# Start of the attention phase: spacing of the compressed-branch prologue against projection work, and the order of the first weighing step

A Trainium2 kernel in Tile, reviewed for correctness before it was run.

## The reference

~~~python
import jax, jax.numpy as jnp
from jax import lax
import numpy as np
D_MODEL = 2048
BATCH = 1
SEQ = 512
DEPTH = 1
PLE_DIM = 256
A_HEADS = 16
A_KV_GROUPS = 4
A_REP = A_HEADS // A_KV_GROUPS
HEAD_DIM = 64
A_WIDTH = A_HEADS * HEAD_DIM
A_KV_WIDTH = A_KV_GROUPS * HEAD_DIM
CMP_LEN = 32
CMP_STRIDE = 16
CMP_RATIO = CMP_LEN // CMP_STRIDE
SEL_BLOCK = 64
SEL_TOP_N = 16
WINDOW = 512
Q_BLOCK = 128
FORCE_BONUS = 1000.0
B_WIDTH = D_MODEL // 2
B_GROUPS = 8
B_GROUP_DIM = B_WIDTH // B_GROUPS
B_CHUNK = 128
N_BRANCHES = 2
NEG = -1e30
EPS = 1e-6
IN_SPLITS = [A_WIDTH,
             6 * A_KV_WIDTH,
             3 * A_HEADS,
             A_WIDTH,
             2 * B_WIDTH,
             B_WIDTH,
             N_BRANCHES * D_MODEL]
IN_WIDTH = int(sum(IN_SPLITS))
SPLIT_IDX = [int(c) for c in np.cumsum(IN_SPLITS)[:-1]]
kernel_name = "hybrid_nsa_gmlp_gated_block"
def rms_norm(x, g):
    xf = x.astype(jnp.float32)
    y = xf * lax.rsqrt(jnp.mean(xf * xf, axis=-1, keepdims=True) + EPS)
    return (y * g.astype(jnp.float32)).astype(x.dtype)
def layer_norm(x, g, b):
    xf = x.astype(jnp.float32)
    mu = jnp.mean(xf, axis=-1, keepdims=True)
    xc = xf - mu
    y = xc * lax.rsqrt(jnp.mean(xc * xc, axis=-1, keepdims=True) + EPS)
    return (y * g.astype(jnp.float32) + b.astype(jnp.float32)).astype(x.dtype)
def alibi_slopes():
    h = np.arange(1, A_HEADS + 1, dtype=np.float32)
    s = np.power(np.float32(2.0), -8.0 * h / A_HEADS).astype(np.float32)
    return jnp.asarray(s.reshape(A_KV_GROUPS, A_REP))
def compress(kv, pe, w1, w2):
    b, s, g, d = kv.shape
    ch = kv.reshape(b, s // CMP_STRIDE, CMP_STRIDE, g, d)
    nc = s // CMP_STRIDE - CMP_RATIO + 1
    blocks = jnp.concatenate([ch[:, r:nc + r] for r in range(CMP_RATIO)], axis=2)
    blocks = blocks + pe[None, None, :, None, :]
    hid = jax.nn.silu(jnp.einsum('bnlgd,lde->bnge', blocks, w1))
    return jnp.einsum('bnge,ef->bngf', hid, w2)
def nsa_attention(q, k_c, v_c, k_s, v_s, k_w, v_w, gate_logits,
                  pe_k, w1_k, w2_k, pe_v, w1_v, w2_v):
    b, s = q.shape[:2]
    q = q.reshape(b, s, A_KV_GROUPS, A_REP, HEAD_DIM)
    kc = compress(k_c, pe_k, w1_k, w2_k)
    vc = compress(v_c, pe_v, w1_v, w2_v)
    nc = kc.shape[1]
    c_end = jnp.arange(nc, dtype=jnp.int32) * CMP_STRIDE + (CMP_LEN - 1)
    ns = s // SEL_BLOCK
    n_top = min(SEL_TOP_N, ns)
    ci = np.arange(nc)[:, None]
    sj = np.arange(ns)[None, :]
    overlap = jnp.asarray(((CMP_STRIDE * ci < SEL_BLOCK * sj + SEL_BLOCK) &
                           (CMP_STRIDE * ci + CMP_LEN > SEL_BLOCK * sj)).astype(np.float32))
    kb = k_s.reshape(b, ns, SEL_BLOCK, A_KV_GROUPS, HEAD_DIM).transpose(0, 3, 1, 2, 4)
    vb = v_s.reshape(b, ns, SEL_BLOCK, A_KV_GROUPS, HEAD_DIM).transpose(0, 3, 1, 2, 4)
    kw = jnp.pad(k_w, ((0, 0), (WINDOW, 0), (0, 0), (0, 0)))
    vw = jnp.pad(v_w, ((0, 0), (WINDOW, 0), (0, 0), (0, 0)))
    slopes = alibi_slopes()
    gates = jax.nn.sigmoid(gate_logits.astype(jnp.float32)).reshape(b, s, 3, A_KV_GROUPS, A_REP)
    scale = HEAD_DIM ** -0.5
    gather = jax.vmap(jax.vmap(lambda blk, ix: blk[ix]))
    sel_off = jnp.arange(SEL_BLOCK, dtype=jnp.int32)
    win_off = jnp.arange(WINDOW + Q_BLOCK, dtype=jnp.int32)
    blk_ids = jnp.arange(ns, dtype=jnp.int32)
    def block_fn(i):
        q0 = i * Q_BLOCK
        qb = lax.dynamic_slice_in_dim(q, q0, Q_BLOCK, axis=1)
        gb = lax.dynamic_slice_in_dim(gates, q0, Q_BLOCK, axis=1)
        t = q0 + jnp.arange(Q_BLOCK, dtype=jnp.int32)
        dc = t[:, None] - c_end[None, :]
        vc_mask = dc >= 0
        sc = jnp.einsum('bqgrd,bngd->bgrqn', qb, kc).astype(jnp.float32) * scale
        sc = jnp.where(vc_mask, sc - slopes[:, :, None, None] * dc.astype(jnp.float32), NEG)
        p_c = jax.nn.softmax(sc, axis=-1) * vc_mask
        o_c = jnp.einsum('bgrqn,bngd->bqgrd', p_c.astype(vc.dtype), vc)
        imp = jnp.einsum('bgrqn,nj->bgqj', p_c, overlap)
        cur = t // SEL_BLOCK
        forced = ((blk_ids[None, :] == 0) | (blk_ids[None, :] == cur[:, None]) |
                  (blk_ids[None, :] == cur[:, None] - 1))
        causal = blk_ids[None, :] * SEL_BLOCK <= t[:, None]
        score = jnp.where(causal, imp + jnp.where(forced, FORCE_BONUS, 0.0), -1.0)
        _, idx = lax.top_k(score, n_top)
        ks = gather(kb, idx)
        vs = gather(vb, idx)
        pos = idx[..., None] * SEL_BLOCK + sel_off
        ds = (t[None, None, :, None, None] - pos)[:, :, None]
        ss = jnp.einsum('bqgrd,bgqnkd->bgrqnk', qb, ks).astype(jnp.float32) * scale
        ss = jnp.where(ds >= 0, ss - slopes[None, :, :, None, None, None] * ds.astype(jnp.float32), NEG)
        p_s = jax.nn.softmax(ss.reshape(b, A_KV_GROUPS, A_REP, Q_BLOCK, n_top * SEL_BLOCK), axis=-1)
        p_s = p_s.reshape(b, A_KV_GROUPS, A_REP, Q_BLOCK, n_top, SEL_BLOCK)
        o_s = jnp.einsum('bgrqnk,bgqnkd->bqgrd', p_s.astype(vs.dtype), vs)
        kwb = lax.dynamic_slice_in_dim(kw, q0, WINDOW + Q_BLOCK, axis=1)
        vwb = lax.dynamic_slice_in_dim(vw, q0, WINDOW + Q_BLOCK, axis=1)
        kp = q0 - WINDOW + win_off
        dw = t[:, None] - kp[None, :]
        vw_mask = (dw >= 0) & (dw < WINDOW) & (kp[None, :] >= 0)
        sw = jnp.einsum('bqgrd,bkgd->bgrqk', qb, kwb).astype(jnp.float32) * scale
        sw = jnp.where(vw_mask, sw - slopes[:, :, None, None] * dw.astype(jnp.float32), NEG)
        p_w = jax.nn.softmax(sw, axis=-1)
        o_w = jnp.einsum('bgrqk,bkgd->bqgrd', p_w.astype(vwb.dtype), vwb)
        o = (gb[:, :, 0, :, :, None] * o_c + gb[:, :, 1, :, :, None] * o_s +
             gb[:, :, 2, :, :, None] * o_w)
        return o.astype(q.dtype)
    out = lax.map(block_fn, jnp.arange(s // Q_BLOCK, dtype=jnp.int32))
    return out.transpose(1, 0, 2, 3, 4, 5).reshape(b, s, A_WIDTH)
def spatial_gating(uv, ln_g, ln_b, w_s, b_s):
    uv = jax.nn.gelu(uv)
    u, v = jnp.split(uv, 2, axis=-1)
    v = layer_norm(v, ln_g, ln_b)
    b, s, _ = v.shape
    v = v.reshape(b, s // B_CHUNK, B_CHUNK, B_GROUPS, B_GROUP_DIM)
    tril = jnp.tril(jnp.ones((B_CHUNK, B_CHUNK), dtype=w_s.dtype))
    sv = jnp.einsum('gts,bcsgd->bctgd', w_s * tril, v) + b_s.T[None, None, :, :, None]
    return u * sv.reshape(b, s, B_WIDTH)
def setup_inputs(seed: int = 0) -> dict:
    key = jax.random.key(seed)
    ks = jax.random.split(key, 24)
    f32 = jnp.float32
    nrm = lambda k, shape, sc: jax.random.normal(k, shape, f32) * sc
    L = DEPTH
    return {
        "x": nrm(ks[0], (BATCH, SEQ, D_MODEL), 1.0),
        "p": nrm(ks[1], (DEPTH, BATCH, SEQ, PLE_DIM), 1.0),
        "norm_g": 1.0 + nrm(ks[2], (L, D_MODEL), 0.05),
        "w_in": nrm(ks[3], (L, D_MODEL, IN_WIDTH), D_MODEL ** -0.5),
        "cmp_pe_k": nrm(ks[4], (L, CMP_LEN, HEAD_DIM), 0.1),
        "cmp_w1_k": nrm(ks[5], (L, CMP_LEN, HEAD_DIM, HEAD_DIM), (CMP_LEN * HEAD_DIM) ** -0.5),
        "cmp_w2_k": nrm(ks[6], (L, HEAD_DIM, HEAD_DIM), HEAD_DIM ** -0.5),
        "cmp_pe_v": nrm(ks[7], (L, CMP_LEN, HEAD_DIM), 0.1),
        "cmp_w1_v": nrm(ks[8], (L, CMP_LEN, HEAD_DIM, HEAD_DIM), (CMP_LEN * HEAD_DIM) ** -0.5),
        "cmp_w2_v": nrm(ks[9], (L, HEAD_DIM, HEAD_DIM), HEAD_DIM ** -0.5),
        "ln_v_g": 1.0 + nrm(ks[10], (L, B_WIDTH), 0.05),
        "ln_v_b": nrm(ks[11], (L, B_WIDTH), 0.02),
        "sgu_w": nrm(ks[12], (L, B_GROUPS, B_CHUNK, B_CHUNK), B_CHUNK ** -0.5),
        "sgu_b": 1.0 + nrm(ks[13], (L, B_GROUPS, B_CHUNK), 0.05),
        "w_up_a": nrm(ks[14], (L, A_WIDTH, D_MODEL), A_WIDTH ** -0.5),
        "w_up_b": nrm(ks[15], (L, B_WIDTH, D_MODEL), B_WIDTH ** -0.5),
        "w_out": nrm(ks[16], (L, D_MODEL, D_MODEL), D_MODEL ** -0.5),
        "w_ple": nrm(ks[17], (L, PLE_DIM, D_MODEL), PLE_DIM ** -0.5),
        "w_ple_gate": nrm(ks[18], (L, D_MODEL, D_MODEL), D_MODEL ** -0.5),
        "final_g": 1.0 + nrm(ks[19], (D_MODEL,), 0.05),
    }
def reference(x, p, norm_g, w_in, cmp_pe_k, cmp_w1_k, cmp_w2_k, cmp_pe_v, cmp_w1_v, cmp_w2_v,
              ln_v_g, ln_v_b, sgu_w, sgu_b, w_up_a, w_up_b, w_out, w_ple, w_ple_gate, final_g):
    b, s, _ = x.shape
    for l in range(DEPTH):
        h = rms_norm(x, norm_g[l])
        proj = h @ w_in[l]
        q, kv, g_logits, z_a, uv, z_b, merge_logits = jnp.split(proj, SPLIT_IDX, axis=-1)
        k_c, v_c, k_s, v_s, k_w, v_w = [t.reshape(b, s, A_KV_GROUPS, HEAD_DIM)
                                        for t in jnp.split(kv, 6, axis=-1)]
        o_a = nsa_attention(q, k_c, v_c, k_s, v_s, k_w, v_w, g_logits,
                            cmp_pe_k[l], cmp_w1_k[l], cmp_w2_k[l],
                            cmp_pe_v[l], cmp_w1_v[l], cmp_w2_v[l]) * jax.nn.silu(z_a)
        o_b = spatial_gating(uv, ln_v_g[l], ln_v_b[l], sgu_w[l], sgu_b[l]) * jax.nn.silu(z_b)
        g_a, g_b = jnp.split(jax.nn.sigmoid(merge_logits), 2, axis=-1)
        merged = g_a * (o_a @ w_up_a[l]) + g_b * (o_b @ w_up_b[l])
        x = x + merged @ w_out[l]
        x = x + jax.nn.sigmoid(x @ w_ple_gate[l]) * (p[l] @ w_ple[l])
    return rms_norm(x, final_g)
_drawn_inputs = setup_inputs
def setup_inputs(seed=0):
    import zlib
    import numpy as np
    out = dict(_drawn_inputs(seed))
    spreads = {}
    factors = {'norm_g': 2.693,
     'cmp_pe_k': 8.0,
     'cmp_w1_k': 4.451,
     'cmp_w2_k': 4.421,
     'cmp_pe_v': 21.044,
     'ln_v_g': 8.0,
     'ln_v_b': 33.621,
     'sgu_b': 6.026}
    for name, (base, spread) in spreads.items():
        noise = np.random.default_rng([zlib.crc32(name.encode()), seed]).standard_normal(out[name].shape)
        drawn = base * np.exp(spread * noise) if base else spread * noise
        out[name] = __import__('jax').numpy.asarray(drawn.astype(out[name].dtype))
    for name, factor in factors.items():
        out[name] = (out[name] * factor).astype(out[name].dtype)
    return out
~~~

## The kernel before

This version passed the check below.

Parts that the change does not touch are left out, as marked.

~~~python
import math
from collections import deque
from contextlib import ExitStack
from functools import partial
import numpy as np
import concourse.bass as bass
import concourse.tile as tile
from concourse import mybir
from concourse._compat import with_exitstack
from concourse.masks import make_identity
F32 = mybir.dt.float32
F32R = mybir.dt.float32r
BF16 = mybir.dt.bfloat16
AF = mybir.ActivationFunctionType
ALU = mybir.AluOpType
AX = mybir.AxisListType
PSUM = bass.MemoryType.PSUM
P = 128
S = 512
D = 2048
TT = S // P
KT = D // P
HEADS = 16
GROUPS = 4
HD = 64
NCMP = 32
EPS = 1e-6
MASKED = -3.0e32
C_Q, C_KV, C_G, C_ZA, C_UV, C_ZB, C_M = 0, 1024, 2560, 2608, 3632, 5680, 6704
SLOPE = [float(v) for v in np.power(
# ... lines 31 to 50 left out
NEEDS = {"1": ("b11",), "5": ("b11", "b12"), "6": ("b12", None), "3": (None,), "7": (), "2": (None,), "4": (None,)}
BANK_OF = {"1": 0, "6": 0, "7": 0, "4": 0, "5": 1, "3": 1, "2": 2}
@with_exitstack
def kernel_body(ctx: ExitStack, tc: tile.TileContext, x, p, norm_g, w_in,
# ... lines 55 to 63 left out
    const = ctx.enter_context(tc.tile_pool(name="const", bufs=1))
    stream = ctx.enter_context(tc.tile_pool(name="stream", bufs=3))
    acts = ctx.enter_context(tc.tile_pool(name="acts", bufs=1))
    psum = ctx.enter_context(tc.tile_pool(name="psum", bufs=2, space=PSUM))
    def bank(kind, name):
        return psum.tile([P, 512], F32, tag=kind, name=name)
    ident = const.tile([P, P], F32, name="ident")
    make_identity(nc, ident)
    eps_t = const.tile([P, 1], F32, name="eps_t")
    nc.gpsimd.memset(eps_t, EPS)
    warm = const.tile([P, 1], F32, name="warm")
    small = const.tile([P, 80], F32, name="small")
# ... lines 76 to 79 left out
    edge = ctx.enter_context(tc.tile_pool(name="edge", bufs=1, side="right"))
    edge.tile([P, 56], F32, name="pad_r")
    ob_h = acts.tile([P, 8, S], F32R, name="ob_h")
    ob_l = acts.tile([P, 8, S], F32R, name="ob_l")
    actp = ctx.enter_context(tc.tile_pool(name="actp", bufs=1, side="right"))
    parts_of = {"h": {}, "l": {}}
    def new_part(i, q, dtype=F32R):
        t = parts_of[i][q] = actp.tile([P, 4, S], dtype, tag=f"{i}{q}", name=f"act_{i}{q}")
# ... lines 88 to 134 left out
    def add_load(tag, src, n, cols):
        r = ring_loads[tag]
        before.append(r[-rings[tag]] if len(r) >= rings[tag] else None)
        r.append(len(loads))
        loads.append((tag, src, n, cols))
        last_sub.append(None)
        return len(loads) - 1
    def weights(job, k, n, c0):
        if job.order:
            k = job.order[k]
        return job.w[k * P:(k + n) * P, c0:c0 + job.cols].rearrange("(k p) c -> p k c", p=P)
    def add_job(job):
        jobs.append(job)
        if job.kind == "S":
            half, c2 = job.kt // 2, job.c2
            ld = {}
            if job.made:
                for pair, names in zip(job.pairs, (("11", "t"), ("22",), ("7",), ("21",))):
                    for j in range(half // 2):
                        for n in names:
                            src = job.made(n, j).rearrange("(k p) c -> p k c", p=P)
                            ld[n, j] = add_load("more" if n in "t7" else "raw", src, 2, job.cols)
                for p, j in products(job):
                    for n in {"3": ("22",), "4": ("21", "t"), "1": ("11",), "7": ("7",)}.get(p, ()):
                        last_sub[ld[n, j]] = len(subs)
                    subs.append((job, p, j, ld))
                return
# ... lines 162 to 171 left out
            for p, j in products(job):
                for tag in job.last(p):
                    last_sub[ld[tag, j]] = len(subs)
                subs.append((job, p, j, ld))
            return
        first = 0
        while first < job.kt:
            n = min(job.per_load, job.kt - first)
            li = add_load("raw", weights(job, first, n, job.c0), n, job.cols)
            for k in range(first, first + n, job.per_sub):
                last_sub[li] = len(subs)
                subs.append((job, k, min(job.per_sub, first + n - k), (li, first)))
            first += n
    raw, parts = {}, {}
    state = {"loads": 0, "sum": 0, "high": 0, "low": 0, "ahead": 0, "more": 1, "pops": 2, "due": 0}
    def load_to(i):
        while state["loads"] <= min(i, len(loads) - 1):
            tag, src, n, cols = loads[state["loads"]]
            if tag == "raw":
                t = stream.tile([P, n, cols], F32, tag="raw", name="raw")
            else:
                t = quad[tag].tile([P, n, cols], F32, tag=tag, name=tag, bufs=rings[tag])
# ... lines 194 to 196 left out
    def load_next():
        while state["loads"] < len(loads):
            b = before[state["loads"]]
            if b is not None and last_sub[b] >= state["low"]:
# ... lines 201 to 206 left out
    def open_quad(*names):
        for name in names:
            st = quad["x" + name] = ExitStack()
            quad[name] = st.enter_context(tc.tile_pool(name="quad_" + name, bufs=1))
# ... lines 211 to 214 left out
    def sum_to(i):
        while state["sum"] <= min(i, len(subs) - 1):
            job, p, j, ld = subs[state["sum"]]
            state["sum"] += 1
# ... lines 219 to 236 left out
    def split_to(i, more=1):
        while state["high"] < len(subs):
# ... lines 239 to 243 left out
            if job.kind == "S":
                hi = quad["pool"].tile([P, 2, job.cols], F32R, tag="hs", name="hs", bufs=3)
            elif k >= job.kt - job.tail:
                hi = f_tiles["tail"]("h", k - job.kt + job.tail)
            else:
                hi = stream.tile([P, n, job.cols], F32R, tag="hi", name="hi", bufs=4)
# ... lines 250 to 254 left out
        while state["low"] <= min(i, len(subs) - 1):
            job, k, n, ld = subs[state["low"]]
            pt = parts[state["low"]]
            if job.kind == "S":
                pt[1] = quad["pool"].tile([P, 2, job.cols], F32R, tag="ls", name="ls", bufs=3)
            elif k >= job.kt - job.tail:
                pt[1] = f_tiles["tail"]("l", k - job.kt + job.tail)
            else:
                pt[1] = stream.tile([P, n, job.cols], F32R, tag="lo", name="lo")
# ... lines 264 to 366 left out
    run = None
    def fill(n):
        for _ in range(n):
            next(run, None)
# ... lines 371 to 383 left out
    def store_keys(st, b, a):
        for i, o in enumerate(st):
            for rows in halves:
                for src, g in zip(halves, (kk(b, 2 * a), kk(b, 2 * a + 1))):
                    nc.gpsimd.dma_start(key_dram[i][rows, g], o[src])
    def evac_kw(a):
        def f(ps):
            st = [stream.tile([P, S], F32R, tag=tag, name="kw" + tag, bufs=n) for tag, n in (("hi", 4), ("lo", 3))]
# ... lines 392 to 398 left out
    def mtile(tag, shape, dtype, name):
        return mix["pool"].tile(shape, dtype, tag=tag, name=name, bufs=2 if tag == "v" else 1)
    def evac_vw(ps):
        w = {}
        def part(t):
            def f():
                o = (quad["pool"].tile([P, GROUPS, 2 * HD], F32R, tag="hs", name="vw", bufs=3) if t > 1 else
# ... lines 406 to 420 left out
    def evac_q(ft):
        def f(ps):
            for hh in range(2):
                h = 2 * ft + hh
                sc = 0.125 / SLOPE[h]
                if ft == 0:
                    q = quad["pool"].tile([P, S], F32R, tag="hs", name="q", bufs=3) if hh else mtile("g0", [P, S], F32R, "q")
                elif ft == 1:
                    q = stream.tile([P, S], F32R, tag="hi", name="q", bufs=4)
# ... lines 430 to 452 left out
    def evac_za(ft):
        def f(ps):
            parts = [slice(a, a + 256) for a in (256, 0) if (ft, a) in half_done]
            if parts:
                t = tmp_pool["p"].tile([P, S], F32, tag=tmp_pool["tag"], name="zt", bufs=tmp_pool["n"])
# ... lines 458 to 461 left out
            def gate():
                nc.vector.scalar_tensor_tensor(out=t, in0=t, scalar=1.0, in1=ps, op0=ALU.add, op1=ALU.mult)
                for sl in parts:
                    e = nc.vector if ft == 7 else nc.gpsimd
                    e.tensor_tensor(out=o_row(ft, sl), in0=o_row(ft, sl), in1=t[:, sl], op=ALU.mult)
                if len(parts) == 1:
                    a = 256 - parts[0].start
                    nc.gpsimd.tensor_copy(o_row(ft, slice(a, a + 256)), t[:, a:a + 256])
# ... lines 470 to 475 left out
    dram = ctx.enter_context(tc.tile_pool(name="dram", bufs=1, space=bass.MemoryType.DRAM))
    spill = dram.tile([S, D], F32, name="spill")
    ob_dram = dram.tile([P, 2, 8, S], F32R, name="ob_d")
    s3_dram = dram.tile([P, 2, 8, 256], F32R, name="s3_d")
    x12_dram = dram.tile([P, 2, 8, 256], F32R, name="x12_d")
    kv_dram = dram.tile([S, 1024], F32, name="kv_d")
    key_dram = [dram.tile([P, 8, S], F32R, name=f"key{i}_d") for i in range(2)]
    v_dram = dram.tile([P, 2, TT, GROUPS, 2 * HD], F32R, name="v_d")
    kvg_dram = dram.tile([P, 704], F32, name="kvg_d")
# ... lines 485 to 487 left out
    q_dram = dram.tile([P, 4, S], F32R, name="q_d")
    w1_dram = dram.tile([P, 8, 2, 2, 2, HD], F32R, name="w1_d")
    tok_dram = dram.tile([P, 8, 2, 260], F32R, name="tok_d")
    sob_dram = {pq: dram.tile([P, 2, 2, 4, 256], F32R, name=f"sob{pq}_d") for pq in ("56", "37")}
    ln_dram = dram.tile([P, 2, 1024], F32, name="ln_d")
    y_dram = dram.tile([S, D], F32, name="y_d")
    ws_dram = dram.tile([P, 8, P], F32, name="ws_d")
# ... lines 495 to 520 left out
    u_dram, vn_dram, zb_dram = (dram.tile([S, 1024], F32, name=n) for n in ("u_d", "vn_d", "zb_d"))
# ... lines 522 to 534 left out
    def evac_quad(final, place=None, tiles=True, minus=False, c21=None, swap=False):
        keep = {}
        def e(p, ps):
            if p in "156":
                tag, pool, bufs = {"15"[swap]: ("s1", quad["pool"], 2), "51"[swap]: ("hi", stream, 4), "6": ("lo", stream, 3)}[p]
                keep[p] = [pool.tile([P, 512], F32, tag=tag, name="keep" + p, bufs=bufs) for _ in range(2)]
# ... lines 541 to 552 left out
            else:
                for t in range(2):
# ... lines 555 to 557 left out
                    elif tiles and not place:
                        o = stream.tile([P, 512], F32, tag="hi", name="c21", bufs=4)
# ... lines 560 to 567 left out
    def final_zb(t, c, o, src):
        g = mix["pool"].tile([P, 512], F32, tag="v", name="g", bufs=2)
# ... lines 570 to 597 left out
    gate_dram = [dram.tile([S, D], F32, name=f"gate{n}") for n in range(2)]
# ... lines 599 to 627 left out
    def place(tag, dtype):
        return actp.tile([P, 4, S], dtype, tag=tag, name="p_" + tag)
# ... lines 630 to 658 left out
    def make(name, w):
        m = {(n, j): dram.tile([256, 1024], F32, name=f"{name}{n}{j}_d") for n in "t7" for j in range(2)}
# ... lines 661 to 682 left out
    x2_dram = dram.tile([S, D], F32, name="x2_d")
    x2t_dram = dram.tile([P, 2, 4, S], F32R, name="x2t_d")
    s3x_dram = dram.tile([P, 2, 8, 256], F32R, name="s3x_d")
# ... lines 686 to 724 left out
    def evac_last(ps, t):
        fg = f_tiles["fg"]
        if t == 0:
            r = f_tiles["rs"] = f_tiles["pool"].tile([P, 2, TT], F32, name="rs")
# ... lines 729 to 732 left out
        sg = stream.tile([P, 512], F32, tag="hi", name="sg", bufs=4)
# ... lines 734 to 738 left out
        if last:
            weighed = stream.tile([P, 512], F32, tag="hi", name="weighed", bufs=4)
# ... lines 741 to 791 left out
    def new_sum():
        return quad["pool"].tile([P, 2, 256], F32, tag="s1", name="sum", bufs=2)
    def sum_chunk(c, fourth=True):
        k1, k2 = slice(2 * c, 2 * c + 2), slice(2 * c + 8, 2 * c + 10)
        w = {}
        def whole():
            t = w["t"] = quad["pool"].tile([P, 4, 256], F32, tag="ls", name="whole", bufs=3)
# ... lines 799 to 805 left out
        def s23():
# ... lines 807 to 811 left out
            st = quad["pool"].tile([P, 2, S], F32R, tag="ls", name="stage", bufs=3)
# ... lines 813 to 836 left out
    with tc.tile_pool(name="xin", bufs=4, side="right") as xin:
        xt = [xin.tile([P, D], F32, tag="xt", name=f"xt{t}") for t in range(TT)]
        pl_in["out"] = xin.tile([P, 4, TT, 512], F32, name="ple", bufs=1)
        p_nat = xin.tile([P, TT, 256], F32, name="p_nat", bufs=1)
        pl_in["h"], pl_in["l"] = ob_h[:, 0:2], ob_l[:, 0:2]
        sq = ob_h[:, 4:8].rearrange("p f t -> p (f t)")
        g_row = xin.tile([KT, P], F32, name="g_row", bufs=1)
        g_col = xin.tile([P, KT], F32, name="g_col", bufs=1)
        st = xin.tile([P, TT, 2], F32, name="st", bufs=1)
        order = xin.tile([P, 1], F32, name="order", bufs=1)
# ... lines 847 to 878 left out
        split_to(3, 0)
        fill(8)
        b = bank("o", "ps_g")
        nc.tensor.transpose(b[:, :KT], g_row, ident[:KT, :KT])
# ... lines 883 to 887 left out
        stats(2)
        fill(8)
        scale(2)
        stats(3)
# ... lines 892 to 894 left out
        nc.gpsimd.tensor_copy(order, st[:, 3, 0:1])
        fill(8)
        split_to(8, 0)
        for k in (0, 2):
            fill(2)
            turn(k)
            turn(k + 1)
            turned(k)
            turned(k + 1)
        fill(4)
        for cg in range(4):
            nc.gpsimd.dma_start(spilled(cg), pl_in["out"][:, cg])
        for k in range(4, KT, 2):
# ... lines 908 to 912 left out
            turned(k + 1)
            fill(2)
        state["more"] = 1
        state["ahead"] = 2
        fill(3)
        split_to(13)
    s4p = ctx.enter_context(tc.tile_pool(name="s4p", bufs=1, side="right"))
    def new_s4(q, dtype=F32R):
        t = s4p.tile([P, 4, S], dtype, tag=f"s4{q}", name=f"s4{q}")
# ... lines 922 to 924 left out
    mix["pool"] = ph_mix.enter_context(tc.tile_pool(name="mix", bufs=1))
# ... lines 926 to 937 left out
    finish("q1")
    assert not background, len(background)
    def load_s3():
        for q in range(2):
            for i, a in enumerate((act_h, act_l)):
                nc.gpsimd.dma_start(a(slice(4 * q, 4 * q + 4), hi_t), s3_dram[:, i, 4 * q:4 * q + 4])
    def sgu_items():
        w = {}
        def load():
            w["bn"] = quad["pool"].tile([8, P], F32, tag="s1", name="bn", bufs=2)
# ... lines 948 to 952 left out
            nc.gpsimd.memset(t, 1.0)
            nc.gpsimd.affine_select(out=t, in_=t, pattern=[[1, P]], compare_op=ALU.is_ge, fill=0.0,
                                    base=0, channel_multiplier=-1)
            for i, src in enumerate((ln_g, ln_b)):
# ... lines 957 to 1140 left out
    def group(g):
        w = {}
        cols = slice(g * P, g * P + P)
        def grab(name, src, tag, bufs):
            w[name] = mix["pool"].tile([P, TT, P], F32, tag=tag, name="mix_" + name, bufs=bufs)
            nc.gpsimd.dma_start(w[name], src[:, cols].rearrange("(t p) c -> p t c", p=P))
        def first():
            grab("v", vn_dram, "v", 2)
            grab("u", u_dram, "g0", 1)
            w["ln"] = mix["pool"].tile([P, 2, P], F32, tag="g1", name="ln")
            nc.gpsimd.dma_start(w["ln"], ln_dram[:, :, cols])
            w["w"] = mix["pool"].tile([P, P], F32, tag="w", name="mix_w")
# ... lines 1153 to 1175 left out
        def turn():
# ... lines 1177 to 1181 left out
            def store():
                if g < 4:
                    o = mix["pool"].tile([P, 2, 256], F32R, tag="v", name="ob", bufs=2)
# ... lines 1185 to 1187 left out
                h, l = (mix["pool"].tile([P, S], F32R, tag="v", name="ob" + n_, bufs=2) for n_ in "hl")
# ... lines 1189 to 1193 left out
    def halves_sums(g):
        w = {}
        def sums():
            f2, o = (mix["pool"].tile([P, S], F32, tag=tag, name="sob") for tag in ("g1", "g0"))
# ... lines 1198 to 1208 left out
        def part(pq):
            def f():
                o = w["o"][pq]
                h = mix["pool"].tile([P, S], F32R, tag="v", name="sobh", bufs=2)
# ... lines 1213 to 1225 left out
    def first_places():
# ... lines 1227 to 1229 left out
        pool = ph_pre.enter_context(tc.tile_pool(name="pre", bufs=1, side="right"))
        pre["qs"] = pool.tile([P, 6, S], F32R, name="qs")
        qs.update((h, new_q(h)) for h in range(4))
        nc.gpsimd.dma_start(pre["qs"][:, 0:4], q_dram)
        kvg = pool.tile([P, 704], F32, name="kvg")
        nc.gpsimd.dma_start(kvg, kvg_dram)
        pre["kc"], pre["vc"], pre["gates"] = places_of(kvg)
        pre["vcb"] = pool.tile([P, 2, P], F32, name="vcb")
        kcp = pre["kcp"] = pool.tile([P, 2, 224], F32R, name="kcp")
        b0 = pre["b0"] = pool.tile([P, S], F32, name="b0")
        c0 = pre["c0"] = pool.tile([P, TT, NCMP], F32, name="c0")
        cm = pre["cm"] = pool.tile([P, NCMP], F32, name="cm")
        nc.gpsimd.memset(kcp.bitcast(F32), 0.0)
        nc.gpsimd.memset(pre["vcb"], 0.0)
    def masks():
        b0, c0, cm = pre["b0"], pre["c0"], pre["cm"]
        nc.gpsimd.iota(b0, pattern=[[1, S]], base=-384, channel_multiplier=-1, allow_small_or_imprecise_dtypes=True)
        nc.gpsimd.affine_select(out=b0, in_=b0, pattern=[[-1, S]], compare_op=ALU.is_ge, fill=MASKED,
                                base=384, channel_multiplier=1)
        nc.gpsimd.iota(c0, pattern=[[-P, TT], [16, NCMP]], base=31, channel_multiplier=-1,
                       allow_small_or_imprecise_dtypes=True)
        nc.gpsimd.affine_select(out=c0, in_=c0, pattern=[[P, TT], [-16, NCMP]], compare_op=ALU.is_ge, fill=MASKED,
                                base=-31, channel_multiplier=1)
        nc.gpsimd.memset(cm, 1.0)
        nc.gpsimd.affine_select(out=cm, in_=cm, pattern=[[-16, NCMP]], compare_op=ALU.is_ge, fill=0.0,
                                base=-31, channel_multiplier=1)
    def last_places():
        close_quad("b12")
        pool = ph_c21.enter_context(tc.tile_pool(name="pre_c", bufs=1, side="right"))
        pre["c21"] = pool.tile([P, 2, S], F32, name="c21")
# ... lines 1260 to 1266 left out
    pre_v = ph_pre.enter_context(tc.tile_pool(name="pre_v", bufs=2, side="right"))
    vt = {}
    def load_values(g):
        vt[g] = pre_v.tile([P, 2, TT, 2 * HD], F32R, tag="vt", name="vt")
        for i in range(2):
            nc.gpsimd.dma_start(vt[g][:, i], v_dram[:, i, :, g])
    kc, vc, gates, kcp, vcb, b0, c0, cm = (pre[n] for n in "kc vc gates kcp vcb b0 c0 cm".split())
    fill(8)
    ph_b = ph_ab.enter_context(ExitStack())
    att = ph_b.enter_context(tc.tile_pool(name="att", bufs=1))
# ... lines 1277 to 1281 left out
    def scores(s):
# ... lines 1283 to 1288 left out
        st = att.tile([P, 2, 2, 2], F32, tag="st", name="st", bufs=6)
        pts = []
        for hh in range(2):
            h = 2 * ft + hh
            b = bank("s", "ps_s")
            q = qs[h][:, i * P:i * P + P]
            o = b[:, :len(br) * n].rearrange("p (b n) -> p b n", b=len(br))
            s0 = kk(br[0], g)
            nc.tensor.matmul(o, q, ob_h[:, s0:s0 + len(br), :n], start=True, stop=False)
            nc.tensor.matmul(o, q, ob_l[:, s0:s0 + len(br), :n], start=False, stop=True)
            pt = (pts[0][:, 256:] if i == 0 and hh else
                  att.tile([P, S], F32, tag="prob", name="prob", bufs=6))
            for j in range(len(br)):
                nc.vector.tensor_tensor_reduce(
                    out=pt[:, j * n:j * n + n], in0=o[:, j], in1=b0[:, 512 - n:], scale=-SLOPE[h], scalar=3.0e38,
                    op0=ALU.add, op1=ALU.min, accum_out=st[:, 0, j, hh:hh + 1])
            pts.append(pt)
        def exps():
            for hh in range(2):
                for j in range(len(br)):
                    sl = pts[hh][:, j * n:j * n + n]
                    nc.scalar.activation(sl, sl, AF.Exp, bias=st[:, 0, j, hh:hh + 1], scale=-1.0,
                                         accum_out=st[:, 1, j, hh:hh + 1])
        deferred.append(lambda: deferred.append(exps))
        prob[s] = (pts, st)
    def weigh(s):
        ft, i, br = slots[s]
        n, nb = (i + 1) * P, len(br)
        pts, st = prob[s]
        nc.vector.reciprocal(st[:, 1, :nb], st[:, 1, :nb])
# ... lines 1319 to 1330 left out
    def blocks(s):
# ... lines 1332 to 1334 left out
        res = []
        for j in range(len(br)):
            ks = list(range(i + 1))
            for a in range(0, len(ks), 2):
                res.append([(j, k) for k in ks[a:a + 2]])
        return res
    moved = {}
    def transpose_probs(s, bi):
# ... lines 1343 to 1347 left out
        for e, (j, k) in enumerate(bl):
            for hh in range(2):
                c = j * n + k * P
                nc.tensor.transpose(b[:, (2 * e + hh) * P:(2 * e + hh + 1) * P], pts[hh][:, c:c + P], ident)
        w = 256 * len(bl)
        hi = att.tile([P, S], F32R, tag="pth", name="pth", bufs=4)
        lo = att.tile([P, S], F32R, tag="ptl", name="ptl", bufs=4)
        split(hi[:, :w], lo[:, :w], b[:, :w], later=True)
        moved[s, bi] = (hi, lo)
    def transposes(s):
        for bi in range(len(blocks(s))):
            transpose_probs(s, bi)
    def values(s, bi):
        ft, i, br = slots[s]
        g = ft // 2
        bl = blocks(s)
        hi, lo = moved.pop((s, bi))
        if i % 2 == 1 and br[0] == 0 and bi == 0:
            obank[ft, i // 2] = bank("o", "ps_o")
        o = obank[ft, i // 2][:, (i % 2) * 256:(i % 2) * 256 + 256]
        for e, (j, k) in enumerate(bl[bi]):
            w = vt[g][:, br[j], k]
            first = br[j] == 0 and bi == 0 and e == 0
            last = br[j] == 1 and bi == len(bl) - 1 and e == len(bl[bi]) - 1
            nc.tensor.matmul(o, w, hi[:, e * 256:e * 256 + 256], start=first, stop=False)
            nc.tensor.matmul(o, w, lo[:, e * 256:e * 256 + 256], start=False, stop=last)
        if i % 2 == 0 and br[-1] == 1 and bi == len(bl) - 1:
            fold(ft, i // 2)
    def fold(ft, hf):
        o = obank.pop((ft, hf)).rearrange("p (i h q) -> p i h q", i=2, h=2)
        dst = o_row(ft, slice(256 * hf, 256 * hf + 256))
        gated = (ft, 256 * hf) in half_done
        tf = att.tile([P, S], F32, tag="zt", name="fold")[:, :256] if gated else dst
        half_done.add((ft, 256 * hf))
        t = tf.rearrange("p (i q) -> p i q", i=2)
        nc.scalar.copy(t[0:64], o[64:128, :, 0])
        nc.scalar.copy(t[64:128], o[0:64, :, 1])
        def add():
            nc.vector.tensor_tensor(out=t[0:64], in0=t[0:64], in1=o[0:64, :, 0], op=ALU.add)
            nc.vector.tensor_tensor(out=t[64:128], in0=t[64:128], in1=o[64:128, :, 1], op=ALU.add)
            nc.gpsimd.tensor_tensor(out=tf, in0=tf, in1=oc_t[ft][:, 256 * hf:256 * hf + 256], op=ALU.add)
            if gated:
                nc.gpsimd.tensor_tensor(out=dst, in0=dst, in1=tf, op=ALU.mult)
        later(add)
    def cmp_keys(g):
        for j in range(2):
            nc.gpsimd.tensor_copy(kcp[:, j, 96:128], kc[:, j, g])
    def cmp_scores(g):
        for ft in (2 * g, 2 * g + 1):
            finish(f"q{ft}")
            flush()
        while not {2 * ft, 2 * ft + 1} <= qs.keys():
            flush()
        b = bank("s", "ps_c")
        for r in range(4):
            for j in range(2):
                nc.tensor.matmul(b, kcp[:, j, 96 - 32 * r:224 - 32 * r], qs[4 * g + r],
                                 start=r == 0 and j == 0, stop=r == 3 and j == 1)
        t = att.tile([P, S], F32, tag="ct", name="ct")
        nc.scalar.copy(t, b)
        pct_t["s"] = t
    def cmp_softmax(g):
        b = bank("s", "ps_c")
        for i in range(TT):
            nc.tensor.transpose(b[:, i * P:i * P + P], pct_t["s"][:, i * P:i * P + P], ident)
        c = att.tile([P, TT, 4, NCMP], F32, tag="ct", name="cs")
        st = att.tile([P, 2, TT, 4], F32, tag="cst", name="cst", bufs=2)
        nc.scalar.copy(c, b.rearrange("p (i r n) -> p i r n", i=TT, r=4))
        def exps():
            for r in range(4):
                nc.scalar.activation(c[:, :, r], c[:, :, r], AF.Exp, scale=SLOPE[4 * g + r])
        def shift():
            nc.vector.tensor_tensor(out=c, in0=c, in1=c0.unsqueeze(2).to_broadcast([P, TT, 4, NCMP]), op=ALU.add)
            deferred.append(largest)
        def largest():
            nc.vector.tensor_reduce(out=st[:, 0], in_=c, axis=AX.X, op=ALU.max)
            deferred.append(less)
        def less():
            nc.vector.tensor_tensor(out=c, in0=c, in1=st[:, 0].unsqueeze(3).to_broadcast([P, TT, 4, NCMP]),
                                    op=ALU.subtract)
            deferred.append(exps)
        deferred.append(shift)
        pct_t["c"] = (c, st)
    def cmp_weigh(g):
        c, st = pct_t["c"]
        nc.vector.tensor_reduce(out=st[:, 0], in_=c, axis=AX.X, op=ALU.add)
        nc.vector.reciprocal(st[:, 0], st[:, 0])
        nc.vector.tensor_tensor(out=st[:, 1], in0=st[:, 0], in1=gates[:, :, 4 * g:4 * g + 4], op=ALU.mult)
        nc.gpsimd.tensor_tensor(out=c, in0=c, in1=st[:, 1].unsqueeze(3).to_broadcast([P, TT, 4, NCMP]), op=ALU.mult)
        nc.gpsimd.tensor_tensor(out=c[:, 0], in0=c[:, 0], in1=cm.unsqueeze(1).to_broadcast([P, 4, NCMP]), op=ALU.mult)
    def cmp_transpose(g):
        c, _ = pct_t["c"]
        b = bank("s", "ps_c")
        for i in range(TT):
            nc.tensor.transpose(b[:, i * P:i * P + P], c[:, i].rearrange("p r n -> p (r n)"), ident)
        t = att.tile([P, S], F32, tag="pct", name="pct")
        nc.scalar.copy(t, b)
        pct_t["p"] = t
        for r in range(4):
            nc.gpsimd.tensor_copy(vcb[32 * r:32 * r + 32, r // 2, (r % 2) * HD:(r % 2) * HD + HD],
                                  vc[32 * r:32 * r + 32, g])
    def cmp_values(ft):
        b = bank("s", "ps_c")
        nc.tensor.matmul(b, vcb[:, ft % 2], pct_t["p"], start=True, stop=True)
        t = att.tile([P, S], F32, tag="oc", name="oc")
        nc.scalar.copy(t, b)
        oc_t[ft] = t
    def load_ob(g):
        k = slice(2 * g, 2 * g + 2)
        for i, o in enumerate((ob_h, ob_l)):
            if g < 2:
                nc.gpsimd.dma_start(o[:, k, lo_t], ob_dram[:, i, k, lo_t])
                nc.gpsimd.dma_start(o[:, k, hi_t], sob_dram["56"][:, 0, i, k])
            else:
                nc.gpsimd.dma_start(o[:, k], ob_dram[:, i, k])
    def add_half(i):
        o, src = made_adds[i]
        nc.gpsimd.dma_start(o, src, accum_op=ALU.add, max_dma_last_dim=4096)
    off_pe = (cmp_keys, cmp_weigh, weigh, load_ob, add_half, load_values)
    cmp_keys(0)
    load_values(0)
    for f, u in zip((cmp_scores, cmp_softmax, cmp_weigh, cmp_transpose), (4, 3, 4, 8)):
        for _ in range(u):
            fill(1)
            flush()
        f(0)
    n = len(slots)
    weight = [1.3 if s // 6 in (2, 4, 6) and s % 6 in (1, 2, 3, 4) else 1.0 for s in range(n + 3)]
    credit, per_weight = 0.0, (phase_b_units - 27 - 11) / sum(weight)
    for s in range(n + 3):
        events = []
        if s < n:
            ft, j = slots[s][0], s % 6
            events.append((scores, s))
        if 1 <= s <= n:
            events.append((weigh, s - 1))
        if 2 <= s <= n + 1:
            events.append((transposes, s - 2))
        vq = [(values, s - 3, bi) for bi in range(len(blocks(s - 3)))] if s >= 3 else []
        if s < n and ft % 2 == 0 and ft > 0 and j == 5:
            events.append((cmp_transpose, ft // 2))
        events += vq[:1]
        late = []
        if s < n:
            if ft % 2 == 1 and ft < 7 and j == 3:
                events.append((cmp_keys, (ft + 1) // 2))
            if ft % 2 == 1 and ft < 7 and j == 5:
                events.append((cmp_scores, (ft + 1) // 2))
            if ft % 2 == 0 and ft > 0 and j in (1, 3):
                events.append(({1: cmp_softmax, 3: cmp_weigh}[j], ft // 2))
            if j == (3 if ft % 2 else 5):
                late.append((cmp_values, ft))
            if ft % 2 == 1 and j == 5:
                events.append((load_ob, ft // 2))
            if ft % 2 == 0 and j == 4 and ft < 6:
                events.append((load_values, ft // 2 + 1))
            if s % 6 == 1:
                events.append((add_half, s // 6))
        events += vq[1:] + late if s % 6 == 5 else late + vq[1:]
        share = per_weight * weight[s] / sum(e[0] not in off_pe for e in events)
        for e in events:
            if e[0] not in off_pe:
                flush()
            e[0](*e[1:])
            if e[0] not in off_pe:
                credit += share
                fill(int(credit))
                credit -= int(credit)
    flush()
    ph_ab.close()
    ph_pre.close()
    open_quad("pool", "more")
    tmp_pool.update(p=quad["pool"], tag="s1", n=2)
    xp = ctx.enter_context(tc.tile_pool(name="xp", bufs=1, side="right"))
    def new_x(dtype=F32):
        t = xp.tile([P, 4, S], dtype, tag="x", name="x")
        return t
    def load_ob_sum(p, t):
        t = ob_slot[p] = t.rearrange("p a s -> p (a s)").rearrange("p (i k s) -> p i k s", i=2, k=4)
        nc.gpsimd.dma_start(t, sob_dram["56" if p in "56" else "37"][:, p in "67"])
    finish("za7")
    load_ob_sum("6", place("l3", F32R))
    load_ob_sum("3", new_x(F32R))
    def gate_pieces(i, hooks):
        def third(rows):
            if not rows[0]:
                gate_places["a"] = place("h3", F32)
            load_gate(1, i + 2, gate_places["a"], rows)
        def first(rows):
            if not rows[0]:
                gate_places["b"] = quad["more"].tile([P, TT, 512], F32, tag="gates", name="gates_b")
            load_gate(1, i, gate_places["b"], rows)
        for hook, f, rows in zip(hooks, (third, third, first, first), ((0, 2), (2, 4)) * 2):
            after_up[hook] = partial(f, rows)
    gate_places = {}
    gate_pieces(0, [("ub0", *h) for h in (("5", 1), ("6", 0), ("3", 0), ("3", 1))])
    gate_pieces(1, (("ub0", "2", 1), ("ub1", "1", 0), ("ub1", "1", 1), ("ub1", "6", 0)))
    after_up["ub0", "5", 0] = lambda: load_ob_sum("7", place("l1", F32R))
    def new_slot(p, tag):
        oa_slot[p] = actp.tile([P, 2, 4, 256], F32R, tag=tag, name="oa" + p)
    for p, tag in zip("15637", ("h2", "l2", "h0", "l0", "h1")):
        new_slot(p, tag)
    def oa_chunk(c):
        f1, f2 = o_row(c), o_row(c + 4)
        w = {}
        def put(src, q, scale=0.5):
            split(oa_slot[q][:, 0, c], oa_slot[q][:, 1, c], src, scale, later=True)
        def sums(i, x, y, op):
            nc.vector.tensor_tensor(out=w["t"][:, i], in0=x, in1=y, op=op)
        def sums_56():
            t = w["t"] = quad["more"].tile([P, 4, 256], F32, tag="oas", name="oas", bufs=2)
            sums(0, f2[:, hi_t], f1[:, hi_t], ALU.subtract)
            sums(1, t[:, 0], f1[:, lo_t], ALU.add)
        def sums_37():
            t = w["t"]
            sums(2, t[:, 1], f2[:, lo_t], ALU.subtract)
            sums(3, f1[:, lo_t], f1[:, hi_t], ALU.subtract)
        def twice(i, a, b, scale):
            def f():
                put(w["t"][:, i], a)
                put(w["t"][:, i + 1], b, scale)
            return f
        return [sums_56, sums_37, twice(0, "5", "6", -0.5), twice(2, "3", "7", 0.5), lambda: put(f1[:, lo_t], "1")]
    def oa_rest(c):
        f2 = o_row(c + 4)
        for q, sl in (("2", lo_t), ("4", hi_t)):
            split(oa_slot[q][:, 0, c], oa_slot[q][:, 1, c], f2[:, sl], 0.5, later=True)
    background.extend([nothing, nothing])
    for c in range(4):
        background.extend(oa_chunk(c))
    state["pops"] = 0.82
    finish("ub1")
    assert not background
    def turn_items(cg, banks):
        def turn(j):
            def f():
                if j == 0:
                    for i in "hl":
                        new_part(i, cg)
                pair = [bank(banks[i], "ps_m") for i in range(2)]
                for i, b in enumerate(pair):
                    for t in range(TT):
                        c = (j + i) * P
                        nc.tensor.transpose(b[:, t * P:t * P + P], a_tiles[cg][:, t, c:c + P], ident)
                for i, b in enumerate(pair):
                    k = 4 * cg + j + i
                    split(act_h(k), act_l(k), b, 0.5, later=True)
            return f
        return [turn(0), nothing, turn(2), nothing]
    gate_places = [o[:, 4 * n:4 * n + 4].bitcast(F32) for o in (ob_h, ob_l) for n in range(2)]
    for _ in range(3):
        flush()
    load_gate(0, 2, gate_places[0])
# ... lines 1601 to 1616 left out
    while background:
        fill(1)
    sums_of["3"][1] = new_s4(1)
    background.extend(second[1:])
# ... lines 1621 to 1630 left out
    def turn_x2(cg, banks, dest, n, third=None):
        for j in (0, 2):
# ... lines 1633 to 1639 left out
            if third:
                third(slice(4 * cg + j, 4 * cg + j + 2), pair)
            fill(n)
    def third_sum(places):
        def f(k, pair):
# ... lines 1645 to 1656 left out
    def quad_places():
        o = quad["pool"].tile([P, 2, 256], F32, tag="hs", name="third", bufs=3)
        st = quad["pool"].tile([P, 2, S], F32R, tag="ls", name="stage", bufs=3)
        return o, st[:, :, lo_t], st[:, :, hi_t]
    def stream_places():
        return [stream.tile([P, 2, 256], dt, tag=tag, name="third", bufs=n)
                for dt, tag, n in ((F32, "lo", 3), (F32R, "hi", 4), (F32R, "lo", 3))]
    def stage(k, b):
        o = quad["pool"].tile([P, 2, S], F32R, tag="hs", name="x2t", bufs=3)
# ... lines 1666 to 1669 left out
    store_x2(0)
    fill(6)
    turn_x2(0, "to", stage, 8, third_sum(quad_places))
    load_x(1, new_x())
# ... lines 1674 to 1676 left out
    load_s3()
    fill(4 * 8)
    turn_x2(1, "gg", lambda k, b: split(ob_h[:, k], ob_h[:, 4 + k], b, later=True), 4,
            third_sum(stream_places))
    load_x(2, new_x())
    fill(4 * 6)
    load_x(3, new_s4(1, F32))
    fill(4 * 6)
    store_x2(2)
    x2_parts = {i: {0: new_part(i, 0)} for i in "hl"}
# ... lines 1687 to 1718 left out
    state["pops"] = 0.8
    fill(10)
    store_x2(3)
    turn_x2(3, "os", lambda k, b: split(act_h(12 + k), act_l(12 + k), b, later=True), 8)
# ... lines 1723 to 1732 left out
    def load_ple(cg, t):
        ple_t[cg] = t
        nc.gpsimd.dma_start(t, spilled(cg))
    fill(4 * 8)
    for q, tag in enumerate(("h2", "l2")):
        s3x.append(place(tag, F32R))
        for n in range(2):
            nc.gpsimd.dma_start(s3x[q][:, :, 256 * n:256 * n + 256], s3x_dram[:, n, 4 * q:4 * q + 4])
    fill(4 * 8)
    assert not background
    load_x2(0, place("l3", F32))
    load_ple(0, new_s4(0, F32))
    load_ple(2, new_s4(1, F32))
    fill(4 * 4)
    load_x2(2, place("l2", F32))
    background.extend(lambda t=t: final_add(0, t) for t in range(TT))
# ... lines 1749 to 1752 left out
    fq = f_tiles["pool"] = ctx.enter_context(tc.tile_pool(name="fq", bufs=1))
    tails = {i: fq.tile([P, 8, 512], F32R, name="t" + i) for i in "hl"}
    f_tiles["tail"] = lambda i, k: tails[i][:, k:k + 1]
    assert not background
    load_x2(1, fq.tile([P, TT, 512], F32, name="x2_1"))
    load_ple(1, fq.tile([P, TT, 512], F32, name="ple_1"))
# ... lines 1759 to 1773 left out
_INS = ["x", "p", "norm_g", "w_in", "cmp_pe_k", "cmp_w1_k", "cmp_w2_k", "cmp_pe_v", "cmp_w1_v", "cmp_w2_v",
        "ln_v_g", "ln_v_b", "sgu_w", "sgu_b", "w_up_a", "w_up_b", "w_out", "w_ple", "w_ple_gate", "final_g"]
_OUTS = [((1, 512, 2048), "float32")]
def kernel(**inputs):
# ... lines 1778 to 1781 left out
    for name in _INS:
        a = np.ascontiguousarray(inputs[name])
        arrays[f"in_{name}_dram"] = a
        args.append(nc.dram_tensor(f"in_{name}_dram", a.shape, mybir.dt.from_np(a.dtype), kind="ExternalInput").ap())
    for i, (shape, dtype) in enumerate(_OUTS):
        dt = mybir.dt.from_np(np.dtype(dtype))
        args.append(nc.dram_tensor(f"out_{i}_dram", shape, dt, kind="ExternalOutput").ap())
# ... lines 1789 to 1793 left out
~~~

## The change

The attention phase interleaves score, softmax and value work with units of the projection matmuls, so that TensorE stays busy while VectorE and ScalarE do the softmax. This version moves one projection unit from before the first `cmp_transpose` to after it, which keeps the prologue at 19 units and gives TensorE work while that transpose is evacuated. It also runs `weigh(0)` ahead of `scores(1)` in the second step. VectorE then finishes the first slot's reciprocals before the next slot's reductions, and the first probability transposes get their input sooner.

~~~diff
--- before.py
+++ after.py
@@ -1465,13 +1465,14 @@
         nc.gpsimd.dma_start(o, src, accum_op=ALU.add, max_dma_last_dim=4096)
     off_pe = (cmp_keys, cmp_weigh, weigh, load_ob, add_half, load_values)
     cmp_keys(0)
     load_values(0)
-    for f, u in zip((cmp_scores, cmp_softmax, cmp_weigh, cmp_transpose), (4, 3, 4, 8)):
+    for f, u in zip((cmp_scores, cmp_softmax, cmp_weigh, cmp_transpose), (4, 3, 4, 7)):
         for _ in range(u):
             fill(1)
             flush()
         f(0)
+    fill(1)
     n = len(slots)
     weight = [1.3 if s // 6 in (2, 4, 6) and s % 6 in (1, 2, 3, 4) else 1.0 for s in range(n + 3)]
     credit, per_weight = 0.0, (phase_b_units - 27 - 11) / sum(weight)
     for s in range(n + 3):
@@ -1479,9 +1480,9 @@
         if s < n:
             ft, j = slots[s][0], s % 6
             events.append((scores, s))
         if 1 <= s <= n:
-            events.append((weigh, s - 1))
+            events.insert(0 if s == 1 else len(events), (weigh, s - 1))
         if 2 <= s <= n + 1:
             events.append((transposes, s - 2))
         vq = [(values, s - 3, bi) for bi in range(len(blocks(s - 3)))] if s >= 3 else []
         if s < n and ft % 2 == 0 and ft > 0 and j == 5:
~~~

## The check

The check is the build for the chip, then a run in the instruction-level simulator with its race detector on. The run must end, and the outputs must be finite and agree with the reference within bounds. The ways it can end:

A. it passes
B. a data race: two accesses to the same memory (SBUF, PSUM or DRAM) that nothing orders, a PSUM bank conflict among them
C. a semaphore race: a wait that different increments can meet, or an increment or clear that is not ordered with a wait and can change what the wait sees
D. deadlock or hang: instructions wait on each other for ever, whether the build finds the cycle, the simulator stops, or the run times out
E. NaN or inf turns up in an output or on the way
F. wrong values: finite, but they differ from the reference by more than the check allows
G. a read of memory that was never written or still holds another tile's data, or an access out of bounds
H. the build refuses the kernel: no space, an operand or instruction that the hardware rules do not allow, or a check of the builder such as low-precision accumulation
I. the chip stops the program with an error

## The review, before the run

**Prologue counts.** The fills were 4+3+4+8 = 19. They are now 4+3+4+7 plus one `fill(1)`, again 19. With the earlier `fill(8)` this matches the 27 in `phase_b_units - 27 - 11`, so the projection stream enters step 0 at the same unit. Every later credit value is unchanged.

**Prologue order.** One `flush()` disappears, but `scores(0)` is a PE event and still gets a `flush()` in front of it. `cmp_transpose(0)` reads `pct_t["c"]`, which `cmp_weigh(0)` finishes directly with no deferral. The deferred chain shift, largest, less, exps needs four flushes before `cmp_weigh`, and its `u` of 4 is untouched. Safe.

**PSUM in the prologue.** `cmp_transpose` takes a bank of tag "s", and its copy to `pct` is issued at once. The moved unit does not change the order of "s" allocations. Tile orders the accesses.

**Event list.** `events.insert(0 if s == 1 else len(events), ...)` appends everywhere except at s = 1. There the list becomes `weigh(0)`, `scores(1)`, `add_half(0)`. The number of PE events stays 1, so `share` does not move.

**Least trusted place: `weigh(0)` against the exponentials of slot 0.**
- `weigh` starts with `nc.vector.reciprocal(st[:, 1, :nb], st[:, 1, :nb])`. The only writer of `st[:, 1]` before it is `exps`, through `accum_out`.
- `scores` queues that writer two levels deep: `deferred.append(lambda: deferred.append(exps))`. Two flushes must therefore pass between `scores(0)` and `weigh(0)`.
- If they do not, Tile sees the read first. The reciprocal then reads bytes of `st` that were never written.

**Counting the flushes.** Step 0 has only `scores(0)`.
- The old order gave fill A after `scores(0)`, one explicit flush before `scores(1)`, then fill B. The explicit flush alone was not enough, so `fill` itself must flush for the old version to have passed, unless a hidden line of `scores` does.
- Later code agrees. After this phase, `oa_chunk` and `turn_items` queue `split(..., later=True)` and are driven mainly by the unit generator. The two-slot "oas" tiles could not rotate unless the unit generator drained the queue.
- The new order leaves only fill A, so at least two of its units must flush.

**Size of fill A.** There are 48 slots, since the code treats six per `ft` with eight `ft`, so `sum(weight)` is 51 + 12·0.3 = 54.6.
- The `w_ple` warm-up uses 32 fills before its spill: 4 column groups, 2 k-tiles, 4 token tiles. That points to four units per sub-block.
- A 128-column projection of 16 k-tiles would then be about 16 units. The reserve of 11 before `finish("za7")` fits such a job.
- With q2 to q7 and za0 to za7 in this phase, there are about 224 units. `per_weight` is about 186/54.6 = 3.4, so fill A is 3 units; with two jobs fewer it is 2.
- One flush per unit then issues `exps` by the second unit, before `weigh(0)`.
- The residual risk is a generator that flushes only once per sub-block of four units. Fill A would then give one flush, and `st[:, 1]` would be read unwritten.

**Engine order and slots.** VectorE now waits in `weigh(0)` for ScalarE's `exps(0)`, which depends only on `scores(0)`. No earlier ScalarE work depends on `scores(1)`, so no cycle forms. The `prob` and `st` rings have six slots each, and `scores` allocates in the same order. The visible part of `weigh` uses only `prob[0]`, which `scores(0)` sets. `transposes(0)` still runs in step 2.

**Races and numerics.** All ordering is generated by Tile, with no manual semaphores in the changed lines. No arithmetic, shape, dtype or address changes. If the exponentials precede the weighing, the values are identical.

Chances: A 80%, B 1%, C 1%, D 3%, E 3%, F 2%, G 8%, H 2%, I 0%.

Forecast: A

## The result

The version read memory that it had not written, or went out of bounds.

~~~text
RuntimeError: Attempt to read data for sbuf tensor st_6434 (id: 993) accessed memory that's potentially conflicting with
  - ls_6175 (line 259, id: 958)
~~~

## The repair

A later version passed the same check. Against the failing version:

~~~diff
--- before.py
+++ after.py
@@ -1475,18 +1475,21 @@
     n = len(slots)
     weight = [1.3 if s // 6 in (2, 4, 6) and s % 6 in (1, 2, 3, 4) else 1.0 for s in range(n + 3)]
     credit, per_weight = 0.0, (phase_b_units - 27 - 11) / sum(weight)
     for s in range(n + 3):
         events = []
         if s < n:
             ft, j = slots[s][0], s % 6
             events.append((scores, s))
         if 1 <= s <= n:
+            if s == 1:
+                flush()
+                flush()
             events.insert(0 if s == 1 else len(events), (weigh, s - 1))
         if 2 <= s <= n + 1:
             events.append((transposes, s - 2))
         vq = [(values, s - 3, bi) for bi in range(len(blocks(s - 3)))] if s >= 3 else []
         if s < n and ft % 2 == 0 and ft > 0 and j == 5:
             events.append((cmp_transpose, ft // 2))
         events += vq[:1]
         late = []
         if s < n:
~~~

## Why

**The fault.** In the second step of the slot loop, the version traces `weigh(0)` before `exps` of slot 0 has been issued. The line at fault is `events.insert(0 if s == 1 else len(events), (weigh, s - 1))`. It puts `(weigh, 0)` ahead of `(scores, 1)`.

**What `weigh` needs.** Its first shown instruction is `nc.vector.reciprocal(st[:, 1, :nb], st[:, 1, :nb])`. In the code shown, the only writes meant to reach that half of `st` ahead of this in-place reciprocal are those of `exps`, through `accum_out=st[:, 1, j, hh:hh + 1]`. The other half, `st[:, 0]`, is written directly in `scores` by `tensor_tensor_reduce`.

**How far away `exps` is.** `scores` queues it with `deferred.append(lambda: deferred.append(exps))`. The two levels suggest that one flush runs the lambda and a later one runs `exps`; the body of `flush` is not shown.

**What lies between `scores(0)` and `weigh(0)`.**
- Before the change: the fill after `scores(0)`, the explicit `flush()` before `scores(1)`, the body of `scores(1)` and the fill after it. Then came `weigh(0)`.
- After the change: the fill after `scores(0)` only. `weigh` is in `off_pe`, so the line `if e[0] not in off_pe:` gives it no flush of its own.

The explicit flushes shown on that path fall from one to none, against a depth of two. One fill and the body of `scores(1)` also drop out of the path.

**The message.** Tile gives `st` its slot at its first write, and `scores(0)` made that write to `st[:, 0]`. The bytes of `st[:, 1]` still belonged to an earlier tile, named `ls` in the message. A tile of that name comes from `quad["pool"]`, in `split_to`. Tile takes dependences from the traced order. The reciprocal stood ahead of the accumulating activations, so nothing made it wait for them.

The simulator refused the read as one of `st_6434` conflicting with `ls_6175`. The message names no instruction. The tag "st" tile of `att` and the reciprocal are the reading that fits the code and the repair.

**The repair.** It adds two `flush()` calls under `if s == 1:`. They run while the step's event list is being built, so before `weigh(0)`. The first can release the inner append and the second can run `exps`. The activations are then traced before the reciprocal, which gets a real dependence on them. This cures the fault rather than silencing the check.

The `insert` stays, and `weigh(0)` keeps its early place. The prologue lines, `(4, 3, 4, 7)` and the lone `fill(1)`, also stay in the version that passed, so they are not the fault by themselves.

**Not settled.** The bodies of `flush` and of the unit generator behind `run` are left out. The earlier pass implies some further progress beyond the one explicit flush: in a fill, in a left-out line of `scores`, or in how `flush` drains the queue. Whether one added flush would be enough is not run. Whether the flush dropped from the prologue left the queue longer is also not shown.

## On a chip

By the code, yes: the reciprocal would take whatever the earlier tile left in those bytes, and the exponentials' sums would reach `st[:, 1]` only afterwards, so slot 0's weights would probably be wrong with nothing to report it. This rests on the code's order of writer and reader; no chip run is shown.

## The review in hindsight

The review named the place and the mechanism, `weigh(0)` against `exps`, and then forecast A.

The step that went wrong is the move from "so `fill` itself must flush for the old version to have passed, unless a hidden line of `scores` does", which the result does not disprove, to the conclusion that the first fill brings two flushes: "One flush per unit then issues `exps` by the second unit". The earlier pass showed only that the whole old path was enough: a fill, a flush, `scores(1)` and another fill. It did not show that the first fill alone was.

The shown code gave a warning. `fill` is only `next(run, None)` in a loop, and the prologue writes `fill(1)` followed by `flush()`. Between `cmp_softmax` and `cmp_weigh` it does so four times, which matches the four levels shift, largest, less and exps. There the code supplies each flush explicitly and does not rely on the fill.

The size of the first fill, "3 units", was also built from an inferred total of about 224 units. With no explicit flush left against a depth of two, the review's own "residual risk" deserved the larger chance.

## What to carry to other kernels

When a consumer is moved across an event that flushes a queue of deferred work, count the explicit flushes left between the queuing line and the consumer, and compare them with the depth of the deferral. An earlier pass proves only that the whole old path was enough, not that a part of it is. Look hardest at the first trips of a software pipeline, where the events that normally flush in between are still missing. A tile written in one half can still hold another tile's bytes in the other half.
